# A change to a kernel

A Trainium2 kernel in Tile. Each change is traced through the code before it is run; then its result is given, and at the end why.

## The inputs

From the reference program:

~~~python
D_MODEL = 1024
BATCH = 1
SEQ = 2048
DEPTH = 1
CTX_LEN = 256
GRID_W = 64
RET_HEADS = 4
RET_DK = 128
RET_DV = 128
RET_CHUNK = 128
RET_W = RET_HEADS * RET_DV
RET_SCALE = RET_DK ** -0.5
ATT_HEADS = 8
ATT_KV_HEADS = 2
ATT_GROUP = ATT_HEADS // ATT_KV_HEADS
ATT_HD = 64
ATT_W = ATT_HEADS * ATT_HD
ATT_SCALE = ATT_HD ** -0.5
Q_BLOCK = 128
MIX_W = RET_W + ATT_W
D_FF = 4 * D_MODEL
ROPE_BASE = 10000.0
EPS = 1e-6
RQ_OFF = 0
RK_OFF = RQ_OFF + RET_HEADS * RET_DK
RV_OFF = RK_OFF + RET_HEADS * RET_DK
RG_OFF = RV_OFF + RET_W
AQ_OFF = RG_OFF + RET_W
AK_OFF = AQ_OFF + ATT_W
AV_OFF = AK_OFF + ATT_KV_HEADS * ATT_HD
D_IN = AV_OFF + ATT_KV_HEADS * ATT_HD
SPLIT_IDX = [RK_OFF, RV_OFF, RG_OFF, AQ_OFF, AK_OFF, AV_OFF]
kernel_name = "hybrid_retention_gqa_dit_layer"
_drawn_inputs = setup_inputs
def setup_inputs(seed: int = 0) -> dict:
    key = jax.random.key(seed)
    ks = jax.random.split(key, 17)
    f32 = jnp.float32
    nrm = lambda k, shape, s: jax.random.normal(k, shape, f32) * s
    base_rate = -(5.0 + jnp.arange(RET_HEADS, dtype=f32)) * np.float32(np.log(2.0))
    return {
        "x": nrm(ks[0], (BATCH, SEQ, D_MODEL), 1.0),
        "c": nrm(ks[1], (BATCH, D_MODEL), 1.0),
        "ctx": nrm(ks[2], (BATCH, CTX_LEN, D_MODEL), 1.0),
        "c_ctx": nrm(ks[3], (D_MODEL,), 1.0),
        "w_mod": nrm(ks[4], (DEPTH, D_MODEL, 6 * D_MODEL), 0.01),
        "b_mod": nrm(ks[5], (DEPTH, 6 * D_MODEL), 0.02),
        "norm1_g": 1.0 + nrm(ks[6], (DEPTH, D_MODEL), 0.02),
        "norm2_g": 1.0 + nrm(ks[7], (DEPTH, D_MODEL), 0.02),
        "w_in": nrm(ks[8], (DEPTH, D_MODEL, D_IN), D_MODEL ** -0.5),
        "w_out": nrm(ks[9], (DEPTH, MIX_W, D_MODEL), MIX_W ** -0.5),
        "ret_log_rate": base_rate[None, None, :] + nrm(ks[10], (DEPTH, 2, RET_HEADS), 0.05),
        "ret_gn_g": 1.0 + nrm(ks[11], (DEPTH, RET_W), 0.02),
        "q_norm_g": 1.0 + nrm(ks[12], (DEPTH, ATT_HD), 0.02),
        "k_norm_g": 1.0 + nrm(ks[13], (DEPTH, ATT_HD), 0.02),
        "w_ff1": nrm(ks[14], (DEPTH, D_MODEL, D_FF), D_MODEL ** -0.5),
        "w_ff2": nrm(ks[15], (DEPTH, D_FF, D_MODEL), D_FF ** -0.5),
        "final_norm_g": 1.0 + nrm(ks[16], (D_MODEL,), 0.02),
    }
def setup_inputs(seed=0):
    import zlib
    import numpy as np
    out = dict(_drawn_inputs(seed))
    spreads = {}
    factors = {'ctx': 4.538,
     'c_ctx': 7.475,
     'norm1_g': 8.0,
     'norm2_g': 8.0,
     'ret_gn_g': 8.0,
     'q_norm_g': 8.0,
     'k_norm_g': 8.0,
     'final_norm_g': 2.86}
    for name, (base, spread) in spreads.items():
        noise = np.random.default_rng([zlib.crc32(name.encode()), seed]).standard_normal(out[name].shape)
        drawn = base * np.exp(spread * noise) if base else spread * noise
        out[name] = jnp.asarray(drawn.astype(out[name].dtype))
    for name, factor in factors.items():
        out[name] = (out[name] * factor).astype(out[name].dtype)
    return out
~~~

## The kernel

This version passes the check below. Parts that the changes do not touch are left out, as marked.

~~~python
import math
from contextlib import ExitStack
import numpy as np
import concourse.bass as bass
import concourse.tile as tile
from concourse import mybir
from concourse._compat import with_exitstack
from concourse.masks import make_identity
F32 = mybir.dt.float32
F32R = mybir.dt.float32r
F16 = mybir.dt.float16
BF16 = mybir.dt.bfloat16
# ... lines 13 to 16 left out
PSUM = bass.MemoryType.PSUM
DRAM = bass.MemoryType.DRAM
P = 128
D = 1024
KT = D // P
# ... lines 22 to 43 left out
def layer_kernel(ctx: ExitStack, tc: tile.TileContext, a: dict, out: bass.AP):
# ... lines 45 to 47 left out
    dram = ctx.enter_context(tc.tile_pool(name="dram", bufs=1, space=DRAM))
    ident = const.tile([P, P], F32, name="ident")
    make_identity(nc, ident)
    def split(hi, lo, src, eng=None):
        nc.scalar.activation(hi, src, AF.Copy)
        (eng or nc.vector).tensor_tensor(lo, src, f32(hi), op=ALU.subtract)
    def split16(hi, lo, src, eng=None):
        nc.scalar.activation(hi, src, AF.Copy)
        (eng or nc.vector).tensor_tensor(lo, src, hi, op=ALU.subtract)
    half = const.tile([P, 8], F32, name="half")
    nc.gpsimd.memset(half, -0.5)
    def rsqrt(pool, src, n, scale, tag):
        v, y = (pool.tile([P, 8], F32, name=f"r{x}_{tag}", tag=f"r{x}")[:, :n] for x in "vy")
        nc.gpsimd.tensor_scalar(v, src, scale, EPS, op0=ALU.mult, op1=ALU.add)
# ... lines 62 to 73 left out
    vm_d = dram.tile([P], F32, name="vm", tag="vm")
    sm_d = dram.tile([P, 6], F32, name="smd", tag="smd")
# ... lines 76 to 104 left out
    class Group:
# ... lines 106 to 108 left out
        def load(self, pool=None, tag="qr", bufs=4):
# ... lines 110 to 140 left out
        def turn(self):
            self.m = psS.tile([P, 4, P], F32, name="mp", tag="mp")
            for h in range(4):
                nc.tensor.transpose(self.m[:, h], self.mt[:, h], ident)
        def rows(self):
            nc.scalar.activation(self.qr[64:, 1], self.m[64:], AF.Copy, scale=1 / ROW)
# ... lines 147 to 155 left out
        def exp(self, kt):
            if kt % 2 == 0:
                self.p[kt // 2] = pp.tile([P, 2, 512], F32, name="p32", tag="p32")
            nc.scalar.activation(self.p[kt // 2][:, kt % 2], self.s.pop(kt), AF.Exp, scale=HD**-0.5)
# ... lines 160 to 162 left out
        def low(self, j, i=None):
            if i in (None, 0):
                self.lo[j] = pp.tile([P, 2, 512], F16, name="plo", tag="plo")
            lo, p, hi = self.lo[j], self.p[j], self.hi[j]
            if i is None:
                nc.gpsimd.tensor_tensor(lo, p, hi, op=ALU.subtract)
            else:
                nc.vector.tensor_tensor(lo[:, i], p[:, i], hi[:, i], op=ALU.subtract)
# ... lines 171 to 200 left out
    with ExitStack() as st, tc.manual_schedule():
# ... lines 202 to 207 left out
        sm = st.enter_context(tc.tile_pool(name="sm", bufs=3, reuse_waits="tile"))
        one = st.enter_context(tc.tile_pool(name="one", bufs=1, reuse_waits="tile"))
        psM = st.enter_context(tc.tile_pool(name="psM", bufs=1, space=PSUM, reuse_waits="tile"))
        psT = st.enter_context(tc.tile_pool(name="psT", bufs=2, space=PSUM, reuse_waits="tile"))
        psO = st.enter_context(tc.tile_pool(name="psO", bufs=5, space=PSUM, reuse_waits="tile"))
# ... lines 213 to 219 left out
        n1 = one.tile([P, KT], F32, name="n1")
        n2 = one.tile([P, KT], F32, name="n2")
        def columns(b, n, ps):
            q = b.shape[0]
            for j in range(n):
                nc.tensor.transpose(ps[:, j, :q], b[:, j * P : (j + 1) * P], ident[:q, :q])
            return ps[:, :n, :q].rearrange("p j (i c r) -> p j i c r", c=2, r=16)[:, :, :, :, 0]
# ... lines 227 to 229 left out
        PARTS = ("hi", "evac", "turned", "low", "vec", "pool", "root", "aux", "turn", "load", "store")
        def do(s, part, fn, *args):
            steps.setdefault((s, part), []).append((fn, args))
# ... lines 233 to 237 left out
        class Modulation:
# ... lines 239 to 242 left out
            def bias(self):
                nc.gpsimd.memset(self.b[64:], 0.0)
                for i in range(2):
                    c = i * D + self.q * self.W
                    src = a["b_mod"][0, c : c + self.W]
                    nc.scalar.dma_start(self.b[32 * i : 32 * i + 32], src.partition_broadcast(32))
            def load(self, k):
                w = self.w[k] = raw("wst").rearrange("p r (i n) -> p r i n", i=2)
                for r in range(2):
                    rows = a["w_mod"][0, (k + r) * P : (k + r + 1) * P, : 2 * D]
                    src = rows.rearrange("p (i n) -> p i n", i=2)[:, :, self.q * self.W : (self.q + 1) * self.W]
                    nc.sync.dma_start(w[:, r], src)
            def product(self, k):
                if k == 0:
                    self.ps = psM.tile([P, 512], F32, name="mps", tag="mps")
                w = self.w.pop(k)
                for r in range(2):
                    for i in range(2):
                        j = 2 * r + i
                        ps, c = self.ps[32 * j : 32 * j + 32, : self.W], cst[:, k + r].rearrange("p a b -> p (a b)")
                        mm(ps, c, w[:, r, i], start=k == 0, stop=k == KT - 2)
            def end(self):
                nc.vector.tensor_tensor(self.b, self.ps[:, : self.W], self.b, op=ALU.add)
            def shift_and_scale(self):
                f = slice(2 * self.q, 2 * self.q + 2)
                scale = sm.tile([P, 2, 2], F32, name="sc", tag="sc")
                ps = columns(self.b, 2, psT.tile([P, 4, P], F32, name="psx", tag="psx"))
                for i, to in enumerate((s1[:, :, f].rearrange("p c j -> p j c"), scale)):
                    nc.vector.tensor_reduce(to, ps[:, :, i::2].rearrange("p j e c -> p j c e"), axis=AX.X, op=ALU.add)
                n = bc(n1[:, f].unsqueeze(2), [P, 2, 2])
                to = a1[:, :, f].rearrange("p c j -> p j c")
                nc.vector.scalar_tensor_tensor(to, scale, 1.0, n, op0=ALU.add, op1=ALU.mult)
        def later_rows(j, use, at):
            x = {}
            def load(i, k):
# ... lines 278 to 288 left out
                    else:
                        nc.vector.scalar_tensor_tensor(acc, w[:, r], c, acc, op0=ALU.mult, op1=ALU.add)
            def bias(i):
                if i == 0:
                    x["b"] = op.tile([P, 512], F32, name="mrow", tag="mrow", bufs=1)
                src = a["b_mod"][0, (j + i) * 512 : (j + i + 1) * 512]
                nc.sync.dma_start(x["b"][32 * i : 32 * i + 32], src.partition_broadcast(32))
            def sums(i):
                if i == 0:
                    x["ps"] = psM.tile([P, 512], F32, name="mps", tag="mps")
                mm(x["ps"][32 * i : 32 * i + 32], ones, x["acc", i], start=True, stop=True)
            def end():
                b = x["b"]
                nc.vector.tensor_tensor(b[:64], x["ps"][:64], b[:64], op=ALU.add)
            for i in range(2):
                for k in range(0, KT, 2):
# ... lines 305 to 315 stand in the diff
                    for j in range(2):
                        row = x["b"][32 * j : 32 * j + 1, :]
                        nc.sync.dma_start(gate_d[r][j * 512 : (j + 1) * 512].unsqueeze(0), row)
                do(s, "store", store)
            return use
# ... lines 321 to 327 stand in the diff
        def shift2(ps):
            nc.vector.tensor_copy(s2.rearrange("p (i j) -> p j i", i=2), ps[:, :, :, 0])
        def scale2(ps):
            a, n = (x.rearrange("p (i j) -> p j i", i=2) for x in (a2, n2))
            nc.vector.scalar_tensor_tensor(a, ps[:, :, :, 0], 1.0, n, op0=ALU.add, op1=ALU.mult)
        GROUPS = [[("c", 0), ("c", 1)] + [("l", i) for i in range(4)]]
        GROUPS += [[("l", i) for i in range(4, 10)], [("l", i) for i in range(10, 16)]]
        class Rows:
            def __init__(self, tiles, k):
                self.tiles, self.k, self.x = tiles, k, {}
            def load(self, n):
                kind, i = self.tiles[n]
                x = self.x[n] = xp.tile([P, D], F32, name=f"x_{kind}{i}", tag="x", bufs=6)
                src = a["ctx"] if kind == "c" else a["x"]
                nc.sync.dma_start(x, src[0, i * P : (i + 1) * P, :])
            def square(self, n):
                if n % self.k == 0:
                    self.ss = sm.tile([P, self.k], F32, name="ss", tag=f"ss{self.k}", bufs=2)
                junk = tp.tile([P, D], BF16, name="junk", tag="junk", bufs=1)
                m = n % self.k
                nc.scalar.activation(junk, self.x[n], AF.Square, accum_out=self.ss[:, m : m + 1])
            def root(self):
                v, self.r = (sm.tile([P, self.k], F32, name=f"x{x}", tag=f"x{x}{self.k}", bufs=2) for x in "vy")
                nc.gpsimd.tensor_scalar(v, self.ss, 1.0 / D, EPS, op0=ALU.mult, op1=ALU.add)
                nc.gpsimd.tensor_tensor(self.r, v, half[:, : self.k], op=ALU.pow)
            def norm(self, n):
                m = n % self.k
                nc.vector.tensor_scalar_mul(self.x[n], self.x[n], self.r[:, m : m + 1])
        class Part:
            def __init__(self, kind, x, h, k, n):
                self.c, self.x, self.k, self.n = 1 if kind == "c" else 0, x, k, n
                self.f = slice(k, k + n)
                self.hi, self.lo = (v[:, self.f] for v in h)
            def turn(self):
                self.ps = psT.tile([P, 4, P], F32, name="psx", tag="psx")[:, : self.n]
                for j in range(self.n):
                    k = self.k + j
                    nc.tensor.transpose(self.ps[:, j], self.x[:, k * P : (k + 1) * P], ident)
            def scale(self):
                self.t = self.x[:, self.k * P : (self.k + self.n) * P].rearrange("p (j t) -> p j t", j=self.n)
                m = bc(a1[:, self.c, self.f].unsqueeze(2), [P, self.n, P])
                nc.vector.tensor_tensor(self.t, self.ps, m, op=ALU.mult)
            def shift(self):
                m = bc(s1[:, self.c, self.f].unsqueeze(2), [P, self.n, P])
                nc.gpsimd.tensor_tensor(self.t, self.t, m, op=ALU.add)
            def high(self):
                nc.scalar.activation(self.hi, self.t, AF.Copy)
            def low(self):
                nc.vector.tensor_tensor(self.lo, self.t, f32(self.hi), op=ALU.subtract)
        def new_h(kind, i):
            return [hp.tile([P, KT, P], F32R, name=f"h{v}_{kind}{i}", tag=f"h{v}") for v in ("hi", "lo")]
        class Weight:
# ... lines 380 to 385 left out
            def high(self, k):
                self.w[k] = [
                    wp.tile([P, 2, 512], F32R, name=f"w{v}", tag=f"w{v}")[:, :, : self.width] for v in ("hi", "lo")
                ]
                nc.scalar.activation(self.w[k][0], self.raw[k], AF.Copy)
            def low(self, k):
                hi, lo = self.w[k]
                nc.vector.tensor_tensor(lo, self.raw.pop(k), f32(hi), op=ALU.subtract)
# ... lines 394 to 409 left out
        def rope(s, x, dst, src, c, sn, h, d, scale=None):
# ... lines 411 to 423 left out
            def add():
                y = dst()
                nc.vector.tensor_tensor(y, x["t1"], x["t2"], op=ALU.add)
                if scale:
                    nc.vector.tensor_tensor(y, y, scale(), op=ALU.mult)
            do(s, "vec", views)
            do(s, "pool", cross)
            do(s + 1, "vec", add)
        def head_norm(s, x, h, tag):
            def square():
                x["sq"] = tp.tile([P, 512], F32, name="sq", tag="sq")[:, : h * HD]
                nc.scalar.activation(x["sq"], x["ps"][:, : h * HD], AF.Square)
# ... lines 436 to 439 left out
            def root():
                x["r"] = rsqrt(sm, x["ss"], h, 1.0 / HD, tag)
            do(s, "evac", square)
            do(s + 1, "vec", total)
            do(s + 1, "root", root)
        def att_tables(s, x, i):
            def load():
# ... lines 447 to 452 left out
            do(s - 1, "load", load)
            do(s + 1, "root", make)
        def new(tag, name, bufs):
            return op.tile([P, 512], F32, name=name, tag=tag, bufs=bufs)
        def post(s, col, kind, i, x):
            row = i if kind == "c" else i + NC
            def evac(func=AF.Copy, scale=1.0, width=512):
                x["x"] = new("xs", "xs", 3)
                nc.scalar.activation(x["x"][:, :width], x["ps"][:, :width], func, scale=scale)
# ... lines 462 to 466 left out
            def turn():
                x["pt"] = psT.tile([P, 4, P], F32, name="psx", tag="psx")
                for h in range(4):
                    nc.tensor.transpose(x["pt"][:, h], x["y"][:, h * P : (h + 1) * P], ident)
            if col in (C_RQ, C_RK):
                do(s + 1, "evac", evac, AF.Copy, RSC if col == C_RK else 1.0)
                if kind == "c":
                    do(s + 2, "store", lambda: nc.sync.dma_start(rk_d[row], x["x"]))
                    return
                def load():
                    x["tb"] = op.tile([P, 2, P], F32, name="rtb", tag="rtb", bufs=3)
                    nc.sync.dma_start(x["tb"], a["ret_cs"][i * P : (i + 1) * P])
                do(s, "load", load)
# ... lines 480 to 489 left out
                if col == C_RK:
                    do(s + 4, "store", lambda: nc.sync.dma_start(rk_d[row], x["y"]))
# ... lines 492 to 496 left out
                do(late, "turn", turn)
                do(late + 1, "turned", turned)
                do(late + 2, "store", lambda: nc.sync.dma_start(dst.rearrange("p (h t) -> p h t", h=H), x["z"]))
            elif col == C_RV:
                do(s + 1, "evac", evac)
                do(s + 2, "store", lambda: nc.sync.dma_start(rv_d[row], x["x"]))
            elif col == C_RG:
# ... lines 504 to 511 left out
                do(s + 3, "vec", greatest)
                do(s + 3, "store", lambda: nc.sync.dma_start(rg_d[i], x["y"]))
            elif col == C_AQ:
# ... lines 515 to 528 left out
                do(s + 4, "turn", turn)
                def high():
                    x["z"] = op.tile([P, 2, 4, P], F16, name="qhl", tag="zs")
                    nc.scalar.activation(x["z"][:, 0], x["pt"], AF.Copy)
                def low():
                    nc.vector.tensor_tensor(x["z"][:, 1], x["pt"], x["z"][:, 0], op=ALU.subtract)
                do(s + 5, "turned", high)
                do(s + 5, "vec", low)
                do(s + 6, "store", lambda: nc.sync.dma_start(aq_d[i], x["z"]))
            else:
                do(s + 1, "evac", evac, AF.Copy, 1.0, 256)
                src = lambda: x["x"][:, 128:256].rearrange("p (g d) -> p g d", g=2)
                do(s + 2, "store", lambda: nc.sync.dma_start(av_d[:, :, row], src()))
# ... lines 542 to 546 left out
                if kind == "c":
# ... lines 548 to 551 left out
                    do(
                        s + 3,
                        "vec",
# ... lines 555 to 569 left out
                def high():
                    x["kh"] = op.tile([P, 2, HD], F16, name="kh", tag="kh")
                    nc.scalar.activation(x["kh"], x["kn"][:, :, 0], AF.Copy)
                def low():
                    nc.vector.tensor_tensor(x["kn"][:, :, 1], x["kn"][:, :, 0], x["kh"], op=ALU.subtract)
# ... lines 575 to 578 left out
                do(s + 4, "hi", high)
                do(s + 5, "low", low)
                do(s + 6, "turn", turn_k)
                do(s + 7, "vec", lambda: nc.vector.tensor_copy(ks[:, :, row * P : (row + 1) * P], x["pt"][:, :2]))
        def value_parts(s):
            x = {}
            def load():
                nc.vector.memset(wv[:, :, :, HD : HD + 1], 1.0)
                for i in range(3):
                    x[i] = xp.tile([P, 2, 6, HD], F32, name="vn", tag="x", bufs=6)
                    nc.sync.dma_start(x[i], av_d[:, :, 6 * i : 6 * i + 6])
            def greatest():
                w = xp.tile([P, P + 8], F32, name="vma", tag="x", bufs=6)
                x["m"], m, x["s"], x["e"] = w[:, :P], w[:, P : P + 4], w[:, P + 4 : P + 5], w[:, P + 5 : P + 6]
                for i in range(3):
                    v = x[i].rearrange("p g k d -> p (g k d)")
                    nc.vector.tensor_reduce(
                        m[:, i : i + 1], v, axis=AX.X, op=ALU.max, apply_absolute_value=True
# ... lines 597 to 604 stand in the diff
                nc.vector.tensor_reduce(e, x["m"], axis=AX.X, op=ALU.max)
                nc.vector.tensor_scalar_max(e, e, 1e-30)
                nc.vector.tensor_single_scalar(e.bitcast(I32), e.bitcast(I32), 0x7F800000, op=ALU.bitwise_and)
                nc.vector.reciprocal(x["s"], e)
                nc.vector.tensor_scalar_mul(x["s"], x["s"], 8192.0)
                nc.vector.tensor_scalar_mul(inv, e, 2.0**-13)
            def scaled(i):
                nc.vector.tensor_scalar_mul(x[i], x[i], x["s"])
            def high(i):
                nc.scalar.activation(wv[:, :, 6 * i : 6 * i + 6, :HD], x[i], AF.Copy)
            def low(i):
                w = wv[:, :, 6 * i : 6 * i + 6]
# ... lines 617 to 628 stand in the diff
            if i < 64:
                return a["w_ff2"][0, (i - 32) * P : (i - 31) * P, :]
            return a["w_out"][0, (i - 64) * P : (i - 63) * P, :]
        def greatest_of(i, s):
            x = {}
            def load():
                x["w"] = raw("wm").rearrange("p a b -> p (a b)")
                nc.sync.dma_start(x["w"], piece_of(i))
            def reduce():
                nc.vector.tensor_reduce(wmx[:, i : i + 1], x["w"], axis=AX.X, op=ALU.max, apply_absolute_value=True)
            do(s - 1, "load", load)
            do(s, "aux", reduce)
        def magnitude_of(i, s):
            x = {}
            def load():
                x["w"] = xp.tile([P, D], F32, name="wm", tag="x", bufs=6)
# ... lines 645 to 648 left out
            do(s - 1, "load", load)
            do(s + 1, "aux", total)
        def ff_scales(s):
            x = {}
            def load():
                w = xp.tile([P, D], F32, name="fs", tag="x", bufs=6)
                x["m"], x["six"] = w[:, 6:774], w[:, :6]
                for i in range(2):
                    x["g", i] = xp.tile([P, D], F32, name="fg", tag="x", bufs=6)
                    nc.sync.dma_start(x["g", i], gate_d[i].partition_broadcast(P))
            def greatest():
                m = x["six"]
                nc.vector.tensor_reduce(
                    m[:, :2], wmx[:, :64].rearrange("p (a b) -> p a b", a=2), axis=AX.X, op=ALU.max
                )
                for i, v in enumerate((a2, s2, wmx[:, 64:72], wmx[:, 72:])):
# ... lines 665 to 672 stand in the diff
            def scales():
                b = x["b"] = sm.tile([P, 16], F32, name="fsb", tag="fsb", bufs=1)
                nc.vector.tensor_reduce(
                    b[:, 10:16], x["m"].rearrange("p (q a) -> p a q", a=6), axis=AX.X, op=ALU.max
                )
                nc.vector.tensor_copy(b[:, :4], b[:, 10:14])
                w1, w2, ma, ms, h, c = (b[:, i : i + 1] for i in range(6))
                nc.vector.scalar_tensor_tensor(h, ma, 32.0, ms, op0=ALU.mult, op1=ALU.add)
                nc.vector.tensor_scalar_mul(h, h, 1.001)
                nc.vector.tensor_tensor(c, ma, ms, op=ALU.add)
                nc.vector.scalar_tensor_tensor(c, w1, 1025.0, c, op0=ALU.mult, op1=ALU.mult)
                for v in (w1, w2, h, c):
                    binade(v)
                nc.vector.reciprocal(b[:, 6:7], h)
                nc.vector.tensor_scalar_mul(b[:, 6:7], b[:, 6:7], 4096.0)
                for v in (a2, s2):
# ... lines 689 to 701 left out
                do(s + 5, "store", lambda: nc.sync.dma_start(gs_d.unsqueeze(0), g[:1]))
            def output_scales():
                b, g = x["b"], x["g", 0]
                w, y, m, t = (b[:, i : i + 1] for i in (14, 15, 8, 9))
                nc.vector.tensor_reduce(m, g, axis=AX.X, op=ALU.max, apply_absolute_value=True)
                for v in (w, y, m):
                    binade(v)
                nc.vector.tensor_scalar_mul(y, y, 2.0**-10)
                nc.vector.tensor_tensor(gns[:, 0:1], y, y, op=ALU.mult)
                nc.vector.tensor_scalar_mul(gns[:, 1:2], gns[:, 0:1], EPS)
                nc.vector.tensor_tensor(t, y, inv, op=ALU.max)
                nc.vector.scalar_tensor_tensor(w, w, 2.0**-12, m, op0=ALU.mult, op1=ALU.mult)
                nc.vector.tensor_tensor(sco, w, t, op=ALU.mult)
                nc.vector.reciprocal(t, sco)
                for i, v in enumerate((y, inv)):
                    h = xp.tile([P, D], F32, name="fh", tag="x", bufs=6)
                    nc.vector.tensor_scalar(h, g, t, v, op0=ALU.mult, op1=ALU.mult)
# ... lines 719 to 726 stand in the diff
            def load():
                x["rel"] = xp.tile([P, 4, P], F32, name="rel", tag="x", bufs=6)
                nc.sync.dma_start(x["rel"], a["rel"])
                w = x["w"] = xp.tile([P, D], F32, name="dw", tag="x", bufs=6)
                nc.sync.dma_start(w[:, :8], a["ret_log_rate"][0].rearrange("a b -> (a b)").partition_broadcast(P))
                nc.sync.dma_start(w[:, 8:10], a["pos"])
                for v, i in zip(("lr", "u", "w1", "ln", "z", "zz", "lg", "big"), (0, 2, 3, 4, 5, 6, 7, 8)):
                    x[v] = w[:, 8 * i : 8 * i + 8]
            def base():
                nc.scalar.activation(x["u"], x["lr"], AF.Exp)
            def series():
                u, w1, z, zz, lg = (x[v] for v in ("u", "w1", "z", "zz", "lg"))
                nc.vector.tensor_scalar(w1, u, -1.0, 1.0, op0=ALU.mult, op1=ALU.add)
                nc.vector.tensor_scalar(z, u, -1.0, 2.0, op0=ALU.mult, op1=ALU.add)
                nc.vector.reciprocal(z, z)
                nc.vector.tensor_mul(z, z, u)
# ... lines 743 to 764 left out
            def tables(h):
# ... lines 766 to 768 left out
                nc.scalar.activation(tf[:, h], rel[:, 2], AF.Exp, scale=lg[:, h : h + 1])
                nc.scalar.activation(tb[:, h], rel[:, 3], AF.Exp, scale=lg[:, 4 + h : 5 + h])
# ... lines 771 to 773 left out
            def rest():
                lg, pos = x["lg"], x["w"][:, 8:10]
                nc.scalar.activation(kd[:, 0], lg[:, 0:4], AF.Exp, scale=pos[:, 0:1])
                nc.scalar.activation(kd[:, 1], lg[:, 4:8], AF.Exp, scale=pos[:, 1:2])
                nc.scalar.activation(cd.rearrange("p a b -> p (a b)"), lg, AF.Exp, scale=128.0)
            do(s, "load", load)
            do(s + 2, "hi", base)
            do(s + 3, "aux", series)
            do(s + 4, "hi", log)
            do(s + 5, "aux", choose)
            for h in range(4):
                do(s + 6, "aux", power, h)
                do(s + 7, "hi", tables, h)
            do(s + 7, "hi", rest)
            do(s + 8, "aux", diagonal)
# ... lines 789 to 800 left out
        for g, G in enumerate(GROUPS):
            for c, (col, width) in enumerate(PLAN[g]):
                first[g, col] = len(units)
                for m, (kind, i) in enumerate(G):
                    if not (kind == "c" and col in (C_RQ, C_RG, C_AQ)):
                        units.append((g, c, m))
        hs = {}
        weights = {(g, c): Weight(*PLAN[g][c]) for g in range(3) for c in range(6)}
        for (g, c), w in weights.items():
            if (g, c) > (0, 0):
                s = first[g, w.col]
                for j in range(4):
                    do(s - 5 + j, "load", w.fetch, 2 * j)
                    do(s - 3 + j if j < 2 else s - 1, "hi", w.high, 2 * j)
                    do(s - 2 + j if j < 2 else s - 1, "low", w.low, 2 * j)
        for g in (1, 2):
            rows = Rows(GROUPS[g], 3)
            s = first[g - 1, C_RV]
            s5 = first[g - 1, C_RG]
            for n in range(6):
                do(s + n, "load", rows.load, n)
                do(s + n + 2, "hi", rows.square, n)
                if n % 3 == 2:
                    do(s + n + 3, "hi", rows.root)
                do((s + 5 if n < 3 else s5 + 2), "vec", rows.norm, n)
            for n in range(6):
                b = s5 + n + (g == 2)
                x = {}
                def turn(g=g, n=n, rows=rows, x=x):
                    kind, i = GROUPS[g][n]
                    hs[g, n] = new_h(kind, i)
                    x["p"] = [Part(kind, rows.x[n], hs[g, n], k, 4) for k in (0, 4)]
                    for p in x["p"]:
                        p.turn()
# ... lines 835 to 837 left out
                do(b, "turn", turn)
                do(b + 1, "vec", each, "scale")
                do(b + 1, "pool", each, "shift")
                do(b + 2, "hi", each, "high")
                do(b + 3, "low", each, "low")
# ... lines 843 to 845 left out
        def slots(*what):
            return [first[g, col] + n for g, col, ns in what for n in ns]
        two = (0, 0, 1, 1, 2, 2, 3, 3, 4, 4, 5, 5)
        at = slots((0, C_RQ, range(4)), (0, C_RV, two), (1, C_AQ, (1, 2, 3, 4)), (1, C_RK, (0, 0, 1, 2, 2, 3, 4, 4, 5)))
        at += slots((1, C_RQ, range(6)), (1, C_RV, range(6)), (2, C_AQ, range(5)), (2, C_RK, range(6)))
        at += slots((2, C_RG, range(6)), (2, C_RQ, range(6)))
        for j, use in ((4, store_gate(0)), (6, turn_rows(shift2)), (8, turn_rows(scale2)), (10, store_gate(1))):
            later_rows(j, use, at)
        for i in range(32):
            greatest_of(i, at.pop(0))
        at = slots((0, C_AKV, range(1, 6)), (0, C_AQ, range(4)), (0, C_RQ, range(4)), (1, C_AQ, range(6)))
# ... lines 857 to 864 left out
        do(s - 1, "store", one_g.load, one, "mb", 2)
        do(s - 1, "vec", one_g.minima, kp)
        beside = {}
        for i in range(NK):
            at = min(s + i + 1, len(units) - 1)
            beside.setdefault(at, []).append(i)
            do(at + 1, "vec", one_g.maximum, i)
        def start():
            G, w0 = GROUPS[0], weights[0, 0]
            rows_ = one.tile([P, 512], F32, name="mb", tag="mb", bufs=2)
            mods = [Modulation(q, rows_) for q in range(4)]
            rows = Rows(G, 2)
            begun = {}
            for n in range(6):
                hs[0, n] = new_h(*G[n])
            order = [("m", 0, 0), ("x", 0), ("m", 0, 2), ("m", 0, 4), ("x", 1), ("m", 0, 6)]
            order += [("w", 0), ("x", 2), ("x", 3), ("m", 1, 0), ("x", 4), ("m", 1, 2), ("x", 5)]
            order += [("m", 1, 4), ("m", 1, 6), ("w", 2)]
            for q in (2, 3):
                order += [("m", q, k) for k in range(0, KT, 2)] + [("w", 2 * q)]
            room = [6]
            def ahead(n=1):
                room[0] += n
                while order and (order[0][0] == "x" or room[0]):
                    what, *at = order.pop(0)
                    if what == "x":
                        rows.load(*at)
                    elif what == "m":
                        room[0] -= 1
                        mods[at[0]].load(at[1])
                    else:
                        room[0] -= 1
# ... lines 897 to 936 stand in the diff
                        products(begun[n], hs[0, n], w0.w, 512, range(2 * q, 2 * q + 2))
# ... lines 938 to 961 stand in the diff
        do(3, "aux", balance, g2)
        assert min(steps)[0] >= 0, min(steps)
        start()
        for s, (g, c, m) in enumerate(units):
            if s < 6:
                continue
            col, width = PLAN[g][c]
            ps = psO.tile([P, 512], F32, name="pso", tag="pso")
            w = weights[g, c].w
            products(ps, hs[g, m], w, width, range(4))
            for i in beside.get(s, ()):
                one_g.piece(i, psO, "pso")
            products(ps, hs[g, m], w, width, range(4, KT))
            done[s]["ps"] = ps
            run_step(s)
# ... lines 977 to 982 left out
    def pool(stack, name, bufs=1, **kw):
        return stack.enter_context(tc.tile_pool(name=name, bufs=bufs, reuse_waits="tile", **kw))
# ... lines 985 to 1021 left out
    def settle(what):
        while what not in settled:
            link()
    def rsqrt_chain(src, n, scale, tag, chain=chain, eps=EPS):
        v, y = (sm.tile([P, n], F32, name=f"c{x}_{tag}", tag=f"c{x}_{tag}") for x in "vy")
        chain.append(lambda: nc.gpsimd.tensor_scalar(v, src, scale, eps, op0=ALU.mult, op1=ALU.add))
# ... lines 1028 to 1031 left out
    def attention():
        for n, g in enumerate(groups):
            k = NK * n
            if n > 0:
                on(k - 14, "dma", g.load)
# ... lines 1037 to 1040 left out
            else:
                on(k + NK, "begin", g.load)
            on(k + NK, "chain", g.least, mts[n % 2])
            on(k + NK + 1, "piece", g.turn)
            on(k + NK + 2, "cast", g.rows)
# ... lines 1046 to 1050 left out
            for j in range(NK // 2):
                on(k + 2 * j + 3, "cast", g.cast, j)
                if j in POOL_PAIRS:
                    on(k + 2 * j + 4, "low", g.low, j)
                else:
                    for i in range(2):
                        on(k + 2 * j + 4 + i, "low", g.low, j, i)
# ... lines 1058 to 1067 left out
    def room_tile(tag, dtype=F32, shape=(P, 512)):
        return rp.tile(list(shape), dtype, name=tag, tag=tag, bufs=BUFS.get(tag, 1))
    RF, R0 = 35, 66
    rets = {}
    def retention(k0):
# ... lines 1073 to 1084 left out
        def product(c, b, hs):
            if 0 in hs:
                x["ps", c] = bank(b)
            for h in hs:
                mm(x["ps", c][:, h], x["kw", c][:, h], x["rv", c][:, h], start=True, stop=True)
        def update(d, c, old, to, tag, hs):
            if 0 in hs:
                x[to] = room_tile(tag, shape=(P, 4, P))
            t, ps = x[to], x["ps", c]
            if old is None:
                nc.scalar.activation(t[:, hs[0] : hs[0] + 2], ps[:, hs[0] : hs[0] + 2], AF.Copy)
                return
            for h in hs:
# ... lines 1098 to 1104 left out
        def score(c, hs):
            if 0 in hs:
                x["ps", c] = bank(0)
            for h in hs:
                mm(x["ps", c][:, h], x["kt", c][:, h], x["qt", c][:, h], start=True, stop=True)
        def mask(c):
            nc.vector.tensor_tensor(new("at", c), x.pop(("ps", c)), dT, op=ALU.mult)
# ... lines 1112 to 1120 left out
        def stats(c, hs):
            if 0 in hs:
                x["st", c] = sm.tile([P, 4, 6], F32, name="bn", tag="bn")
                x["mv", c] = sm.tile([P, 4, 2], F32, name="mv", tag="mv")
            for h in hs:
                nc.vector.bn_stats(x["st", c][:, h], x["o", c][:, h])
            for h in hs:
                nc.vector.bn_aggr(x["mv", c][:, h], x["st", c][:, h])
        def root(c):
            mv = x["mv", c]
            r = x["r", c] = rsqrt_chain(mv[:, :, 1], 4, gns[:, 0:1], "gn", eps=gns[:, 1:2])
            mr = x["mr", c] = sm.tile([P, 4], F32, name="mr", tag="mr")
            chain.insert(
                -1, lambda: nc.gpsimd.tensor_scalar(mr, mv[:, :, 0], -1.0, 1.0, op0=ALU.mult, op1=ALU.mult)
            )
            chain.append(lambda: nc.gpsimd.tensor_tensor(mr, mr, r, op=ALU.mult))
            chain.append(lambda: settled.add(("gn", c)))
        def norm(c, h):
            settle(("gn", c))
            o, r, mr = x["o", c][:, h], x["r", c], x["mr", c]
            nc.scalar.activation(o, o, AF.Identity, scale=r[:, h : h + 1], bias=mr[:, h : h + 1])
# ... lines 1142 to 1147 left out
        for n, (d, c) in enumerate(todo):
# ... lines 1149 to 1151 left out
            on(k, "pe", product, c, n % 2, (0, 1))
            on(k + 1, "pe", product, c, n % 2, (2, 3))
# ... lines 1154 to 1162 left out
        for n in range(NT):
# ... lines 1164 to 1173 left out
            if c > 0:
                on(k - 1, "late", weigh, 1, c + NC)
                on(k + 3, "pe", product, c + NC, 0, (0, 1))
                on(k + 4, "pe", product, c + NC, 0, (2, 3))
# ... lines 1178 to 1183 left out
            on(k + 11, "late", root, c)
            for h in range(4):
                on(k + 18 + k % 2 + (h // 2 * 2), "late", norm, c, h)
# ... lines 1187 to 1222 left out
    def output_tile(t, k, last):
# ... lines 1224 to 1231 left out
                nc.tensor.transpose(y["ps"][:, q], src[:, q * P : (q + 1) * P], ident)
# ... lines 1233 to 1237 left out
                nc.vector.tensor_tensor(y[w, 1], y["ps"], y[w, 0], op=ALU.subtract)
        def product(n, k):
            if k == 0:
                y["acc", n] = bank(n if last else 0, (P, 512))
            w = "ra"[k // 4]
            hi, lo = y[w, 0][:, k % 4], y[w, 1][:, k % 4]
            wh, wl = (wo[:, k, i, n * 512 : (n + 1) * 512] for i in range(2))
            mm(y["acc", n], hi, wh, start=k == 0, stop=False)
            mm(y["acc", n], hi, wl, start=False, stop=False)
            mm(y["acc", n], lo, wh, start=False, stop=k == KT - 1)
# ... lines 1248 to 1251 left out
        def square(n):
            if n == 0:
                y["ss"] = sm.tile([P, 2], F32, name="ss", tag="ss")
            c = slice(n * 512, (n + 1) * 512)
            junk = xp.tile([P, 512], F32, name="junk", tag="u")
            nc.scalar.activation(junk, y["x"][:, c], AF.Square, accum_out=y["ss"][:, n : n + 1])
        def store_x():
            nc.sync.dma_start(x1_d[t], y["x"])
        def root():
            ss = y["ss"]
            chain.append(lambda: nc.vector.tensor_tensor(ss[:, :1], ss[:, :1], ss[:, 1:], op=ALU.add))
            y["r"] = rsqrt_chain(ss[:, :1], 1, 1.0 / D, "f")
            chain.append(lambda: settled.add(("f", t)))
        def norm():
            settle(("f", t))
            nc.gpsimd.tensor_scalar(y["x"], y["x"], y["r"], 1.0, op0=ALU.mult, op1=ALU.mult)
# ... lines 1268 to 1270 left out
                nc.tensor.transpose(y["ps"][:, i], y["x"][:, (4 * q + i) * P : (4 * q + i + 1) * P], ident)
# ... lines 1272 to 1274 left out
            nc.vector.tensor_tensor(u, y["ps"], bc(a2[:, s].unsqueeze(2), [P, 4, P]), op=ALU.mult)
# ... lines 1276 to 1291 left out
        for j, at in enumerate(places):
            on(k + at, "pe", product, j // 8, j % 8)
        on(k + places[7] + 1 + (not last), "early", add, 0)
        on(k + places[7] + 2 + (not last), "cast", square, 0)
        made = k + places[15] + 1
        on(made, "early", add, 1)
        on(made, "cast", square, 1)
        on(made + 1, "dma", store_x)
        on(made + 1, "late", root)
        on(made + 4, "late", norm)
# ... lines 1302 to 1313 left out
    def h_pair(hf, j):
# ... lines 1315 to 1319 left out
        def add(to, p, q, at=None):
            x[to] = x[at] if at else xp.tile([P, 4, P], F32, name="hs", tag="hu", bufs=3)
# ... lines 1322 to 1326 left out
        def store():
            if "made" in x:
                i, f = x.pop("made")
                nc.sync.dma_start(hf_d[i][:, :, :, j * P : (j + 1) * P], f)
# ... lines 1331 to 1333 left out
        def step(fn, *at):
            store()
            fn(*at)
        return [lambda at=at: step(*at) for at in steps] + [store]
    for i in range(3):
        on(18 + i, "begin", more_keys, 0, i)
# ... lines 1340 to 1366 left out
        def tile(self, shape, dtype, name):
            pool, tag, n = self.slots[self.n % len(self.slots)]
            self.n += 1
            return pool.tile(list(shape), dtype, name=name, tag=tag, bufs=n)
    hs = {}
# ... lines 1372 to 1378 left out
    def open_late():
# ... lines 1380 to 1390 left out
        for i in range(7):
            hs[1, i] = ff["h"][1].tile([P, 2, 4, 512], F16, name="hf", tag="hf")
# ... lines 1393 to 1411 left out
    def hi_w1(n, i):
        if n < len(ITEMS):
            w = w1[n, i] = ff["w"].tile([P, 2, 4, P], F16, "w1f")
            nc.scalar.activation(w[:, 0], raw1[n, FORMS1[i]], AF.Copy, scale=sc1)
# ... lines 1416 to 1423 left out
    def fetch_h(i):
        h = hs[0, i] = ff["h"][0].tile([P, 2, 4, 512], F16, name="hf", tag="hf")
        nc.sync.dma_start(h, hf_d[i])
    pu = {}
    def up_part(n, i, hf, k):
        if k == 0:
            pu[hf, i] = ff["ps"].tile([P, 512], F32, "pu")
        whi, wlo = (w1[n, i][:, x, k] for x in range(2))
        hi, lo = (hs[hf, i][:, x, k] for x in range(2))
# ... lines 1433 to 1435 left out
    def up_out(at, n, i, hf):
        ps = pu.pop((hf, i))
# ... lines 1438 to 1442 left out
        def done(r, f, tg):
            on(at + 1, "relu", lambda: nc.scalar.activation(r, r, AF.Relu, scale=scu))
            on(at + 2, "square", lambda: nc.gpsimd.tensor_tensor(r, r, r, op=ALU.mult))
# ... lines 1446 to 1463 left out
        rd, slot = PLACE[b]
        dst = u_d[rd][hf][:, :, blk, slot].rearrange("q p t -> p q t")
        nc.sync.dma_start(dst, r.rearrange("p (q t) -> p q t", q=4))
    def seven(b0, source, tiles, low, kinds, scale=None):
# ... lines 1468 to 1472 left out
        def add(to, p, q, at=None):
            x[to] = x[at] if at else xp.tile([P, 512], F32, name="bs", tag="hu", bufs=3)
            nc.gpsimd.tensor_tensor(x[to], x[p], x[q], op=ALU.subtract)
        def hi(w):
            x["f", w] = low[0](kinds[w])
            kw = {"scale": scale} if scale is not None else {}
            nc.scalar.activation(x["f", w][0], x[w] if len(x["f", w][0].shape) == 2 else x[w].rearrange("p (k t) -> p k t", k=4), AF.Copy, **kw)
        def lo(w):
            f = x["f", w]
            src = x[w] if len(f[0].shape) == 2 else x[w].rearrange("p (k t) -> p k t", k=4)
            if scale is not None:
                nc.vector.scalar_tensor_tensor(f[1], src, scale, f[0], op0=ALU.mult, op1=ALU.subtract)
# ... lines 1485 to 1489 left out
        sums = [("t1", "b12", "b11"), ("t2", "b22", "t1"), ("t3", "b22", "b12", "b12"), ("t4", "b21", "t2", "t1")]
        for at, s in zip((0, 1, 2, 4), sums):
            on(b0 + at, "sum", add, *s)
        for at, w in enumerate(("b11", "b21", "t1", "t2", "b22", "t3", "t4")):
            on(b0 + at, "hi", hi, w)
            on(b0 + at + 1, "lo", lo, w)
            if low[1]:
                on(b0 + at + 3, "dma", lambda w=w: low[1](kinds[w], x["f", w]))
    def h_forms(b0, j):
        def tile_of(i):
            f = hs[1, i][:, :, :, j * P : (j + 1) * P]
# ... lines 1501 to 1509 left out
        rd, slot = PLACE[b]
# ... lines 1511 to 1521 left out
    def prelude(k0):
# ... lines 1523 to 1525 left out
        on(k0, "begin", open_early)
# ... lines 1527 to 1544 left out
    on(made_at + 1, "begin", open_late)
    prelude(done)
    PHASES = ("begin", "scores", "piece", "maximum", "early", "exp", "cast", "low", "chain", "pe", "values")
# ... lines 1548 to 1550 left out
    def up_jobs():
# ... lines 1552 to 1557 left out
        for n in range(len(ITEMS) - 1):
# ... lines 1559 to 1563 left out
            on(first.get((n, 0), 0), "dma", fetch_w1, n + 2)
# ... lines 1565 to 1596 left out
    def sum_u(p, to, x, y, op, at=None):
# ... lines 1598 to 1607 left out
        ps = pu[i] = ff["ps"].tile([P, 512], F32, "pd")
# ... lines 1609 to 1615 left out
        ps = pu.pop(i)
# ... lines 1617 to 1636 left out
    sums = {}
    def gate(at, p, g, n, c):
# ... lines 1639 to 1643 left out
        on(at + 1, "square", lambda: eng.tensor_tensor(c, c, ff["g2"][:, s], op=ALU.mult))
        eng2 = nc.vector if n or fast else nc.gpsimd
        on(at + 2, "lo" if eng2 is nc.vector else "square", lambda: eng2.tensor_tensor(y, y, c, op=ALU.add))
# ... lines 1647 to 1650 left out
        def square():
            if n == 0:
                sums[p, g] = ff["sm"].tile([P, 2], F32, name="ss", tag=f"ss{g}")
            junk = ff["sm"].tile([P, 512], BF16, name="junk", tag="junk", bufs=1)
            nc.scalar.activation(junk, y, AF.Square, accum_out=sums[p, g][:, n : n + 1])
        on(at + 3, "relu", square)
        if n == 1:
            on(at + 4, "lo", ending, at + 4, p, g)
    def ending(at, p, g):
        ss, y, t = sums.pop((p, g)), ys.pop((p, g)), tiles_of(p)[g]
# ... lines 1661 to 1663 left out
        for step in steps:
            on(at, "square", step)
        def whole(c):
            nc.vector.scalar_tensor_tensor(y[:, c], y[:, c], r, ff["fg"][:, c], op0=ALU.mult, op1=ALU.mult)
        def store(c):
            nc.sync.dma_start(out[0, t * P : (t + 1) * P, c], y[:, c])
        n = 2 if p == len(PAIRS) - 1 else 1
        for i in range(n):
            c = slice(i * D // n, (i + 1) * D // n)
            on(at + 1, "lo", whole, c)
            on(at + 1 if n == 2 else at + 3, "dma" if n == 1 else "lo", store, c)
# ... lines 1675 to 1694 left out
    FPHASES = ("pe", "sum", "hi", "lo", "relu", "out", "square", "late", "dma")
    with tc.manual_schedule():
        for k in range(min(events)[0], max(made_at + 1, last) + 1):
            for phase in PHASES:
                run(k, phase)
                if phase in ("maximum", "low", "late"):
# ... lines 1701 to 1733 left out
def kernel(**inputs):
# ... lines 1735 to 1740 left out
    arrays = {
# ... lines 1742 to 1744 left out
        "n1": cols(a["norm1_g"][0]),
# ... lines 1746 to 1762 left out
~~~

## The check

Each version is built for the chip and then run in the instruction-level simulator with its race detector on. The run must end, and the outputs must be finite and agree with the reference within bounds. A version can fail by a data race, a semaphore race, a deadlock, NaN or inf, wrong values, a read of memory that it has not written, or a refusal by the build. The simulator fills memory that was never written with NaN and refuses most reads of bytes that still belong to an earlier tile. Tile gives a tile its slot at its first write; tiles of one tag take their slots in the order in which the code first writes them, while other ready work may be reordered; a deadlock over slots is found when the kernel is built. The race detector takes semaphore waits and drains, with what follows from them, as order. Queue order serves between TensorE's matmuls and transposes, except in the row-tile case below; on another engine it does not order a compute instruction's write after an earlier compute instruction's read, whatever the distance. It also counts as data races, when nothing orders them, two engines on one PSUM bank and 32-partition quadrant, reads included; two matmuls from different row tiles of one tiling mode into one bank and quadrant; and two Pool instructions in which different Q7 cores both read or both write the same 16 partitions, the cores being counted from each operand's start partition. A wait on an engine's compute instruction covers its earlier compute instructions. Most reads of SBUF or PSUM bytes last written under another tensor's name are refused, padding included.

## Change 1, to the kernel above

~~~diff
--- before.py
+++ after.py
@@ -305,11 +305,11 @@
                     s = at.pop(0)
                     do(s - 1, "load", load, i, k)
                     do(s, "aux", add, i, k)
-                do(s + 1, "turn", sums, i)
+                do(s + 2, "turn", sums, i)
             for i in range(2):
                 do(s, "load", bias, i)
-            do(s + 2, "vec", end)
-            use(s + 3, x)
+            do(s + 3, "vec", end)
+            use(s + 4, x)
         def store_gate(r):
             def use(s, x):
                 def store():
@@ -321,7 +321,7 @@
         def turn_rows(end):
             def use(s, x):
                 def turn():
-                    x["t"] = columns(x["b"][:64], 4, x["ps"].rearrange("p (j t) -> p j t", j=4))
+                    x["t"] = columns(x["b"][:64], 4, psO.tile([P, 4, P], F32, name="psc", tag="pso"))
                 do(s, "turn", turn)
                 do(s + 1, "vec", lambda: end(x["t"]))
             return use
@@ -597,8 +597,9 @@
                     )
                 nc.vector.tensor_reduce(m[:, 3:], m[:, :3], axis=AX.X, op=ALU.max)
                 x["w"] = m[:, 3:]
+            def store():
+                nc.sync.dma_start(vm_d, x["w"])
             def spread():
-                nc.sync.dma_start(vm_d, x["w"])
                 nc.sync.dma_start(x["m"], vm_d.partition_broadcast(P))
             def scale():
                 e = x["e"]
@@ -617,12 +618,13 @@
                 nc.vector.tensor_tensor(w[:, :, :, HD + 1 : VW], x[i], w[:, :, :, :HD], op=ALU.subtract)
             do(s, "load", load)
             do(s + 2, "aux", greatest)
-            do(s + 2, "load", spread)
-            do(s + 4, "aux", scale)
+            do(s + 3, "store", store)
+            do(s + 5, "store", spread)
+            do(s + 7, "aux", scale)
             for i in range(3):
-                do(s + 4 + i, "aux", scaled, i)
-                do(s + 5 + i, "hi", high, i)
-                do(s + 6 + i, "low", low, i)
+                do(s + 7 + i, "aux", scaled, i)
+                do(s + 8 + i, "hi", high, i)
+                do(s + 9 + i, "low", low, i)
         def piece_of(i):
             if i < 32:
                 return a["w_ff1"][0, i // 4 * P : (i // 4 + 1) * P, i % 4 * D : (i % 4 + 1) * D]
@@ -665,8 +667,9 @@
                     nc.vector.tensor_reduce(
                         m[:, 2 + i : 3 + i], v, axis=AX.X, op=ALU.max, apply_absolute_value=True
                     )
+            def store():
+                nc.sync.dma_start(sm_d, x["six"])
             def spread():
-                nc.sync.dma_start(sm_d, x["six"])
                 nc.sync.dma_start(
                     x["m"], sm_d.rearrange("p a -> (p a)").partition_broadcast(P)
                 )
@@ -719,8 +722,9 @@
                     do(s + 6, "store", lambda i=i, h=h: nc.sync.dma_start(g1_d[i].unsqueeze(0), h[:1]))
             do(s - 1, "load", load)
             do(s + 1, "aux", greatest)
-            do(s + 1, "load", spread)
-            do(s + 4, "aux", scales)
+            do(s + 1, "store", store)
+            do(s + 3, "store", spread)
+            do(s + 5, "aux", scales)
             do(s + 5, "aux", output_scales)
         def decay_tables(s):
             x = {}
@@ -897,40 +901,40 @@
                         w0.fetch(*at)
             for m in mods[:2]:
                 m.bias()
+            nc.sync.dma_start(n1, a["n1"])
             ahead(0)
-            nc.sync.dma_start(n1, a["n1"])
+            def settle(*ns):
+                for n in ns:
+                    rows.square(n)
+                rows.root()
+                for n in ns:
+                    rows.norm(n)
             for k in range(0, KT, 2):
                 mods[0].product(k)
                 ahead()
-            for n in range(2):
-                rows.square(n)
-            rows.root()
+            settle(0, 1)
             mods[0].end()
             mods[0].shift_and_scale()
-            for n in range(2):
-                rows.norm(n)
             w0.high(0)
             w0.low(0)
             ahead()
+            parts = {}
+            def begin(q, n):
+                if q < 4 and n < 6:
+                    p = parts[q, n] = Part(G[n][0], rows.x[n], hs[0, n], 2 * q, 2)
+                    p.turn()
+                    p.scale()
+                    p.shift()
+            begin(0, 0)
+            begin(0, 1)
+            settle(2, 3)
             for q in range(4):
-                parts = [Part(G[n][0], rows.x.get(n), hs[0, n], 2 * q, 2) for n in range(6)]
-                def begin(n):
-                    if n < 6:
-                        parts[n].x = rows.x[n]
-                        parts[n].turn()
-                        parts[n].scale()
-                        parts[n].shift()
-                begin(0)
-                begin(1)
                 for n in range(6):
-                    parts[n].high()
-                    parts[n].low()
-                    if q == 0 and n in (0, 1):
-                        for j in range(2):
-                            rows.square(2 * n + 2 + j)
-                        rows.root()
-                        for j in range(2):
-                            rows.norm(2 * n + 2 + j)
+                    parts[q, n].high()
+                    parts[q, n].low()
+                    begin(q, n + 2)
+                    if q == 0 and n == 1:
+                        settle(4, 5)
                     if n < 5:
                         if q == 0:
                             begun[n] = psO.tile([P, 512], F32, name="pso", tag="pso")
@@ -938,24 +942,26 @@
                     elif q == 3:
                         begun[n] = psO.tile([P, 512], F32, name="pso", tag="pso")
                         products(begun[n], hs[0, n], w0.w, 512, range(KT))
-                    begin(n + 2)
-                    if q < 3:
-                        if n < 4:
-                            mods[q + 1].product(2 * n)
-                            ahead()
-                        if n == 3:
-                            w0.high(2 * q + 2)
-                            w0.low(2 * q + 2)
-                            ahead()
-                        if n == 4:
-                            mods[q + 1].end()
-                    else:
+                    if q == 3:
                         done[n]["ps"] = begun[n]
                         run_step(n)
-                if q < 3:
-                    mods[q + 1].shift_and_scale()
-                    if q + 2 < 4:
-                        mods[q + 2].bias()
+                        continue
+                    m = mods[q + 1]
+                    if n < 2:
+                        for k in (4 * n, 4 * n + 2):
+                            m.product(k)
+                            ahead()
+                    if n == 1:
+                        m.end()
+                    if n == 2:
+                        m.shift_and_scale()
+                        w0.high(2 * q + 2)
+                        w0.low(2 * q + 2)
+                        ahead()
+                        if q + 2 < 4:
+                            mods[q + 2].bias()
+                    if n in (3, 4):
+                        begin(q + 1, n - 3)
         do(0, "load", lambda: nc.sync.dma_start(n2, a["n2"]))
         do(0, "load", lambda: nc.sync.dma_start(g2.rearrange("p a b c -> p (a b c)"), a["qkg"].partition_broadcast(P)))
         do(1, "load", lambda: nc.sync.dma_start(gnb, a["ret_gn_g"][0].partition_broadcast(P)))
~~~

### Trace

1. The hunks, in order.
   - `later_rows`: `sums` moves from s+1 to s+2, `end` from s+2 to s+3, `use` from s+3 to s+4. Touches tags `mrow` (bufs=1) and `mps` (bufs=1).
   - `turn_rows`: transposes go to a new `psO` tile `psc`, tag `pso`, instead of `x["ps"]`.
   - `value_parts`: the `vm_d` write and the broadcast read become two parts at s+3 and s+5; scale work starts at s+7. Tag `x`, bufs=6.
   - `ff_scales`: the same split for `sm_d`, at s+1 and s+3; `scales` moves to s+5.
   - `start`, first part: the `n1` load moves up, `settle` wraps square, root and norm, `begin` takes `(q, n)`.
   - `start`, loop: modulation products move to n=0,1, `end` to n=1, columns and weight split to n=2, the next quarter's turns to n=3,4.

2. `psc` is [P,4,P] F32, 2 KiB per partition, one bank. The pools total 1+2+5 = 8 banks, and the tag existed already, so no bank is added. `columns` writes `ps[:, j, :64]` for j=0..3. `shift2` and `scale2` read only positions inside those 64 columns, all written under `psc`. TensorE may write PSUM and VectorE may read it. At its step the live `pso` tiles are the current unit's, possibly the previous unit's, and `psc`, read at the next `vec`. The printed lines show no fifth holder outside the later `one_g.piece` steps.

3. Are the modulation and weight loads of `start` issued before use? `room` is 6. `ahead(0)` issues m(0,0), x0, m(0,2), m(0,4), x1, m(0,6), w0, x2, x3, m(1,0), x4, and stops at m(1,2). The four calls beside `mods[0].product` issue m(1,2), x5, m(1,4), m(1,6), w2. The call after `w0.low(0)` issues m(2,0).
   - q=0: n=0 issues m(2,2), m(2,4); n=1 issues m(2,6), w4; n=2 issues m(3,0).
   - q=1: n=0 issues m(3,2), m(3,4); n=1 issues m(3,6), w6.
   - q=2, the last with modulation: `w0.high(6)` finds w6 loaded.
   Products use k = 4n and 4n+2, so 0, 2, 4, 6. Every pop has a load ahead of it.

4. Does a `Part` exist before `high`, with its scale and shift known? (0,0) and (0,1) begin before the loop. `begin(q, n + 2)` makes 2..5 at n=0..3. (q+1,0) and (q+1,1) begin at n=3,4, after `m.shift_and_scale()` at n=2. Tiles 2,3 are normalised before the loop and 4,5 at n=1, ahead of `begin(0, 4)` at n=2. The writes of `a1` and `s1` precede their reads. The `psT` tiles are read immediately by `scale`.

5. `mps` in `start`: `mods[q+1].product(0)` comes after `mods[q].end()`, one quarter earlier, so the single slot frees. `mods[q+2].bias()` follows both earlier uses of the row tile. How `self.b` divides `rows_` is in lines left out.

6. The DRAM round trips: `vm_d` is written at s+3 and read at s+5, `sm_d` at s+1 and s+3. The Trainium skill's DMA page says one queue does not order a read after an earlier DMA's write, and that a completion wait is needed. Both tensors are DRAM pool tiles, whose accesses are tracked, so the wait is generated. `x["m"]` is filled before `scale` at s+7 and `scales` at s+5. Whether the longer hold on tag `x` clashes with a sixth later tile depends on call steps left out.

7. `later_rows` takes 8 entries of `at` per call: two i, four k. The list opens with RQ+0..3, then V+0,0,1,1,2,2,3,3,4,4,5,5, where V is `first[0, C_RV]`.
   - Call 1 (j=4, `store_gate(0)`): RQ+0,1,2,3 and V+0,0,1,1. Final s = V+1.
   - Call 2 (j=6, `turn_rows(shift2)`): V+2,2,3,3,4,4,5,5. Final s = V+5.
   - Call 3 (j=8): group 1 AQ+1..4, RK+0,0,1,2. Final s = group 1's RK+2, in a later group.

8. Does the one `mrow` slot still free in time? The writer is `nc.sync.dma_start(x["b"][32 * i : 32 * i + 32], ...)`, registered by `do(s, "load", bias, i)`; the tile is `op.tile(..., tag="mrow", bufs=1)`. Call 2 first writes its tile in part `load` of step V+5.
   Call 1's tile has its last readers in `store_gate`: two `nc.sync.dma_start(gate_d[r]..., row)` in part `store` of the step given to `use`. Before the change that was (V+1)+3 = V+4, one step before the write. After it, it is (V+1)+4 = V+5, the same step.

9. Within a step the order is `PARTS = (..., "turn", "load", "store")`: `load` precedes `store`. The body of `run_step` is left out, but that tuple is the printed order of parts. So in step V+5 the code first writes call 2's `mrow` tile, then issues call 1's gate stores. The first write needs the slot, and the slot frees only once the gate stores have read the old tile. Both are on the `nc.sync` queue under `tc.manual_schedule()`, so the stores sit behind the load that waits for them.

10. Could anything break that cycle? The tile is a fresh one, made at `i == 0`, not a reuse of the old name, and bufs=1 leaves no second slot. The two calls hold separate `x` dictionaries, so the old tile is still named by the store closure. A reorder would need the stores traced earlier, and they are registered for part `store` of V+5 exactly. The cycle is closed: bias load waits for release, release waits for the gate store, and the gate store follows the bias load.

11. The other pairs: call 2's row is turned at V+9, and call 3 writes at group 1's RK+2, later. `mps` for call 1 is read at V+4 and call 2 writes it first at its i=0 `sums`, (V+3)+2 = V+5, in order.

12. Weighing: `start`, `psc` and the DRAM splits close on the printed lines. The one-step delay of `use` in `later_rows` makes two lifetimes of the single `mrow` slot overlap in step V+5, on every schedule. The forecast is a slot deadlock, expected to be found while the kernel is built.

Verdict before the run: it deadlocks (chance of passing: 6 in 100).

### Result

The version deadlocked.

~~~text
DeadlockException: Deadlock detected!
Tile mrow_2147 (needed by I-2148, InstDMACopy from kernel.py::295) is waiting for a slot of tag 'mrow' (without tag= or offset=, a tile's tag is its name) of pool 'op' (bufs=1); all of that tag's slots are held by mrow_1924.
Tile xs_2228 (needed by I-2229, InstActivation from kernel.py::461) is waiting for a slot of tag 'xs' (without tag= or offset=, a tile's tag is its name) of pool 'op' (bufs=3); all of that tag's slots are held by xs_2070, xs_2129, xs_2181.
Tile psx_2360 (needed by I-2361, InstMatmult from kernel.py::365) is waiting for a slot of tag 'psx' (without tag= or offset=, a tile's tag is its name) of pool 'psT' (bufs=2); all of that tag's slots are held by psx_2299, psx_2304.
If the tiles on a line above must be live at the same time, raise bufs= for their tag or give some of them another tag.
  line 1765, in kernel: with tile.TileContext(nc, schedule_with_timeline_sim=True) as tc:
~~~

## Trying a fix

Steps 8 to 10 found this fault: mrow_2147 is call 2's row, mrow_1924 call 1's, and bufs=1 leaves one slot. A repair must put `bias` behind the previous gate stores; moving its load by the same one step as `sums`, `end` and `use` does so.

~~~diff
--- before.py
+++ after.py
@@ -308,5 +308,5 @@
                 do(s + 2, "turn", sums, i)
             for i in range(2):
-                do(s, "load", bias, i)
+                do(s + 1, "load", bias, i)
             do(s + 3, "vec", end)
             use(s + 4, x)
~~~

Call 2's bias load moves to V+6, behind call 1's gate stores at V+5, and still comes two steps before `end` at V+8. No tile or byte is added. The xs and psx lines are likely consequences of the blocked sync queue. The remaining risk is a later deadlock hidden so far, chiefly over tag `x`, whose tiles `value_parts` now holds longer, or over left-out accumulator tiles. Chance of passing: 77 in 100.

The patched version passed the check.

The pass confirms that the later bias load breaks the slot cycle and that none of the deadlocks the forecast feared over tag `x` or the left-out accumulator tiles stops this version; the patched version was not run on a chip. The patch cures the fault for the check. It keeps every hunk of the change, and gives up only one step of lead for the bias load. The "must" of the fix is too strong: a second slot for `mrow`, 2 KiB more per partition if the memory has room, would also let the load go ahead of the gate stores.

## Why change 1 failed

The deciding rule is Tile's: tiles of one tag share its `bufs` slots, and with `bufs=1` the next tile's first write waits for the last use of the one before. Under `tc.manual_schedule()` that last use must not come behind the waiting DMA on its own queue. Before the change, `use(s + 3, x)` put the gate stores at V+4, one step ahead of the load.

On a chip. The build stops while the instructions are being ordered, so no program exists and nothing reaches a chip.

The trace in hindsight. The forecast was right, by the real cause. Steps 7 to 9 decided it, and recounted they hold.

Step 9 took the order of parts from the tuple, since the body of `run_step` is left out; the message fits that reading. Step 2's count of live `pso` tiles, step 5's division of `rows_` and step 6's hold on tag `x` rested on left-out lines, and step 6's generated wait on Tile's tracking. Step 12 was therefore wrong to say that `start`, `psc` and the DRAM splits close on the printed lines. The patched version keeps all four pieces of code, so its pass settles those doubts for the simulator.

To carry over. When the last use of a tile is moved later, recompute the step and part of the first write of the tile that takes its slot, which with `bufs=1` is the next tile of the tag. Compare the two in the order in which the code issues the parts: the last use must not stand behind that write on one queue, nor wait in any other way for what stands behind it.
